# A change to a kernel

A Trainium2 kernel in Tile. Each change is traced through the code before it is run; then its result is given, and at the end why.

## The inputs

From the reference program:

~~~python
D_MODEL = 1024
BATCH = 1
SEQ = 512
DEPTH = 1
CHUNK = 64
N_HEADS = 16
N_KV_HEADS = 4
HEAD_DIM = 64
WINDOW = 128
WINDOW_CHUNKS = WINDOW // CHUNK
N_BUCKETS = 32
MAX_DISTANCE = 128
LRU_WIDTH = D_MODEL
LRU_BLOCKS = 16
LRU_BLOCK = LRU_WIDTH // LRU_BLOCKS
CONV_WIDTH = 4
LRU_C = 8.0
D_FF = 2816
RMS_EPS = 1e-6
Q_W = N_HEADS * HEAD_DIM
KV_W = N_KV_HEADS * HEAD_DIM
IN_W = Q_W + 2 * KV_W + 2 * LRU_WIDTH
N_BRANCHES = 2
NEG_INF = -1e30
kernel_name = "hybrid_rglru_swa_sink_macaron"
_drawn_inputs = setup_inputs
def setup_inputs(seed: int = 0) -> dict:
    key = jax.random.key(seed)
    ks = jax.random.split(key, 32)
    f32 = jnp.float32
    L, D = DEPTH, D_MODEL
    def nrm(k, shape, scale):
        return jax.random.normal(k, shape, f32) * scale
    def gain(k):
        return 1.0 + 0.05 * jax.random.normal(k, (L, D), f32)
    a0 = jax.random.uniform(ks[10], (L, LRU_WIDTH), f32, 0.9, 0.999)
    return {
        "x": jax.random.normal(ks[0], (BATCH, SEQ, D), f32),
        "ffn1_pre_g": gain(ks[1]),
        "ffn1_w1": nrm(ks[2], (L, D, D_FF), D ** -0.5),
        "ffn1_w3": nrm(ks[3], (L, D, D_FF), D ** -0.5),
        "ffn1_w2": nrm(ks[4], (L, D_FF, D), D_FF ** -0.5),
        "ffn1_post_g": gain(ks[5]),
        "mix_pre_g": gain(ks[6]),
        "w_in": nrm(ks[7], (L, D, IN_W), D ** -0.5),
        "conv_w": nrm(ks[8], (L, CONV_WIDTH, LRU_WIDTH), CONV_WIDTH ** -0.5),
        "conv_b": nrm(ks[9], (L, LRU_WIDTH), 0.02),
        "rg_a_w": nrm(ks[11], (L, LRU_BLOCKS, LRU_BLOCK, LRU_BLOCK), LRU_BLOCK ** -0.5),
        "rg_a_b": nrm(ks[12], (L, LRU_WIDTH), 0.1),
        "rg_x_w": nrm(ks[13], (L, LRU_BLOCKS, LRU_BLOCK, LRU_BLOCK), LRU_BLOCK ** -0.5),
        "rg_x_b": nrm(ks[14], (L, LRU_WIDTH), 0.1),
        "lru_lambda": jnp.log(a0) - jnp.log1p(-a0),
        "w_lru_out": nrm(ks[15], (L, LRU_WIDTH, D), LRU_WIDTH ** -0.5),
        "attn_sinks": nrm(ks[16], (L, N_HEADS), 0.5),
        "rel_bias": nrm(ks[17], (N_BUCKETS, N_HEADS), 0.5),
        "w_attn_out": nrm(ks[18], (L, Q_W, D), Q_W ** -0.5),
        "w_gate": nrm(ks[19], (L, D, N_BRANCHES * D), D ** -0.5),
        "b_gate": nrm(ks[20], (L, N_BRANCHES * D), 0.1),
        "w_o": nrm(ks[21], (L, D, D), D ** -0.5),
        "mix_post_g": gain(ks[22]),
        "ffn2_pre_g": gain(ks[23]),
        "ffn2_w1": nrm(ks[24], (L, D, D_FF), D ** -0.5),
        "ffn2_w3": nrm(ks[25], (L, D, D_FF), D ** -0.5),
        "ffn2_w2": nrm(ks[26], (L, D_FF, D), D_FF ** -0.5),
        "ffn2_post_g": gain(ks[27]),
    }
def setup_inputs(seed=0):
    import zlib
    import numpy as np
    out = dict(_drawn_inputs(seed))
    spreads = {}
    factors = {'rg_a_b': 3.773, 'attn_sinks': 8.0, 'ffn2_post_g': 3.935}
    for name, (base, spread) in spreads.items():
        noise = np.random.default_rng([zlib.crc32(name.encode()), seed]).standard_normal(out[name].shape)
        drawn = base * np.exp(spread * noise) if base else spread * noise
        out[name] = __import__('jax').numpy.asarray(drawn.astype(out[name].dtype))
    for name, factor in factors.items():
        out[name] = (out[name] * factor).astype(out[name].dtype)
    return out
~~~

## The kernel

This version passes the check below. Parts that the changes do not touch are left out, as marked.

~~~python
from contextlib import ExitStack
import numpy as np
import concourse.bass as bass
import concourse.tile as tile
from concourse import mybir
from concourse._compat import with_exitstack
from concourse.masks import make_identity
F32 = mybir.dt.float32
F32R = mybir.dt.float32r
AF = mybir.ActivationFunctionType
ALU = mybir.AluOpType
P = 128
SEQ = 512
D = 1024
KT = D // P
D_FF = 2816
FT = D_FF // P
NT = SEQ // P
N_HEADS = 16
# ... lines 20 to 22 left out
EPS = 1e-6
# ... lines 24 to 40 left out
def hybrid_layer(ctx: ExitStack, tc: tile.TileContext, a: dict, out: bass.AP):
    nc = tc.nc
    act, dve, pool, pe, sp = nc.scalar, nc.vector, nc.gpsimd, nc.tensor, nc.sync
    cp = ctx.enter_context(tc.tile_pool(name="cp", bufs=1))
# ... lines 45 to 48 left out
    def slot(shape, dt=F32, name="s"):
        uid[0] += 1
        return sb.tile(shape, dt, tag="slot", name=f"{name}_{uid[0]}")
    def bank(name="ps"):
        uid[0] += 1
        return pp.tile([P, 512], F32, tag="ps", name=f"{name}_{uid[0]}")
    def small(w, name="m", bufs=4):
        uid[0] += 1
        return sm.tile([P, w], F32, tag=f"sm{w}", name=f"{name}_{uid[0]}", bufs={1: 11, 4: 12}.get(w, bufs))
    def f32(ap):
        return ap.bitcast(F32)
# ... lines 60 to 65 left out
    veps = cp.tile([P, NT], F32, name="veps")
    cp.tile([P, 168], F32, name="gap")
    sm.tile([P, 240], F32, name="gap2", bufs=1)
    uT = cp.tile([P, 2, KT, SEQ], F32R, name="uT")
    h = {}
    h_scr = tc.dram_tile([NT, P, D], F32, name="h_scr")
    def h_load(src):
        for t in range(NT):
# ... lines 74 to 81 stand in the diff
            order.extend([(na, i), (nb, i)])
        for i in range(n, FT, 2):
# ... lines 84 to 90 stand in the diff
    order += [("wq", 0), ("wq", 1)]
    paired.update(range(len(order), len(order) + 8))
    order += [("xg", i) for i in range(8)]
    att_units = [("wq", 2), ("lru", 0), ("wq", 3), ("lru", 1), ("wq", 4), ("wq", 5), ("lru", 2), ("lru", 3)]
    att_units += [("wq", 6), ("lru", 4), ("wq", 7), ("lru", 5), ("lru", 6), ("lru", 7)]
    att_units += [("wg", i) for i in range(8, WGP)]
    order += att_units
    paired.update(range(len(order), len(order) + 16 - WGP))
    order += [("wg", i) for i in range(WGP, 16)]
# ... lines 100 to 106 stand in the diff
    def dma_one(k):
        if k not in loaded:
            nm, i = order[k]
            raws[k] = slot([P, D], name=f"raw_{nm}{i}")
            sp.dma_start(out=raws[k], in_=a[nm][i * P : (i + 1) * P, :])
            loaded.add(k)
    def dma_to(n):
        while st["dma"] < min(n, len(order)):
            dma_one(st["dma"])
            st["dma"] += 1
    def split_dma(r, src, shape=(P, D), hi=None):
        lo = slot(list(shape), F32R, name="wlo")
        if hi is None:
            hi = slot(list(shape), F32R, name="whi")
            act.activation(hi, r, AF.Copy)
        act.activation(lo, r, AF.Copy, scale=-1.0)
        pool.dma_start(out=lo, in_=src, accum_op=ALU.add)
        return hi, lo
    def split_to(n):
        while st["split"] < min(n, len(order)) and st["split"] not in paired:
            k = st["split"]
            dma_to(k + 1)
            r = raws.pop(k)
            if order[k] in BY_DMA:
                nm, i = order[k]
                pairs[k] = split_dma(r, a[nm][i * P : (i + 1) * P, :])
            else:
                hi = slot([P, D], F32R, name="whi")
                lo = slot([P, D], F32R, name="wlo")
                if order[k] in BY_POOL:
                    pool.tensor_copy(hi, r)
                else:
                    act.activation(hi, r, AF.Copy)
                dve.tensor_tensor(out=lo, in0=r, in1=f32(hi), op=ALU.subtract)
                pairs[k] = (hi, lo)
            st["split"] += 1
    def get(nm, i, ahead=2, rawahead=3):
        k = st["get"]
        assert order[k] == (nm, i), (order[k], nm, i)
        dma_to(k + 1 + ahead)
        split_to(k + 1 + ahead)
        dma_to(st["split"] + rawahead)
        st["get"] += 1
        return pairs.pop(k)
    due = []
    now = [0]
    def later(n, fn, rank=1):
        uid[0] += 1
        due.append((now[0] + n, rank, uid[0], fn))
    def point(flush=False):
        now[0] += 1
        while True:
            first = min((d[0] for d in due), default=None)
            if first is None or (first > now[0] and not flush):
                return
            item = min(d for d in due if d[0] == first) if flush else min((d for d in due if d[0] <= now[0]), key=lambda d: d[1:])
            due.remove(item)
            item[3]()
    def split2(hi, lo, src):
        act.activation(hi, src, AF.Copy)
        dve.tensor_tensor(out=lo, in0=src, in1=f32(hi), op=ALU.subtract)
    def mm_feat(ps, w, c0=0, c1=SEQ, xh=None, xl=None, ks=range(KT)):
# ... lines 169 to 178 left out
    def unit(nm, i, **kw):
        w = get(nm, i)
        ps = bank("f")
        mm_feat(ps, w, **kw)
        return ps
    def mm_tok(acc, x, t, w, first, last, ns=(0, 1)):
        wh, wl = w
        c = slice(t * P, (t + 1) * P)
        for n in ns:
            s = slice(n * 512, (n + 1) * 512)
            pe.matmul(acc[n], x[:, 0, c], wh[:, s], start=first, stop=False)
            pe.matmul(acc[n], x[:, 0, c], wl[:, s], start=False, stop=False)
            pe.matmul(acc[n], x[:, 1, c], wh[:, s], start=False, stop=last)
    NEWT = -0.5 * D**0.5
    class Rstd2:
        def first(self, ss, eps=D * EPS):
            self.b, self.v, self.r, self.e, self.r2 = (small(1, x) for x in ("b", "v", "r", "e", "r2"))
            dve.tensor_scalar(out=self.b, in0=ss[:, 0:1], scalar1=eps, scalar2=None, op0=ALU.add)
        def root(self, ss):
            act.activation(self.r, ss[:, 1:2], AF.Abs_reciprocal_sqrt, bias=self.b)
            dve.tensor_scalar(out=self.v, in0=ss[:, 1:2], scalar1=self.b, scalar2=None, op0=ALU.add)
        def value(self):
            dve.tensor_scalar(out=self.e, in0=self.r, scalar1=self.v, scalar2=self.r, op0=ALU.mult, op1=ALU.mult)
            dve.tensor_scalar(out=self.r2, in0=self.e, scalar1=-3.0, scalar2=self.r, op0=ALU.add, op1=ALU.mult)
            return self.r2
    def rstd4(s4):
        v, r, e, r2 = (small(NT, x) for x in ("v", "r", "e", "r2"))
        dve.tensor_scalar(out=v, in0=s4, scalar1=D * EPS, scalar2=None, op0=ALU.add)
# ... lines 207 to 209 left out
        dve.scalar_tensor_tensor(out=r2, in0=e, scalar=-3.0, in1=r, op0=ALU.add, op1=ALU.mult)
        dve.tensor_scalar(out=veps, in0=v, scalar1=EPS, scalar2=None, op0=ALU.mult)
        return r2
    def bcast(name):
        t = slot([P, D], name=f"bc_{name}")
# ... lines 215 to 226 stand in the diff
            if n:
                rs.root(ss)
            else:
                rs.first(ss, eps)
        r = rs.value()
        if mid:
            mid()
        if last:
            cs = [slice(0, 512), slice(512, 768), slice(768, D)]
        for n, c in enumerate(cs):
# ... lines 237 to 243 stand in the diff
        rs = Rstd2()
        def half(n, c):
            act.activation(junk[:, c], h[t][:, c], AF.Square, accum_out=ss[:, n : n + 1])
# ... lines 247 to 253 stand in the diff
        rs.root(ss)
        r = rs.value()
        dve.scalar_tensor_tensor(out=hg[:, :512], in0=ht[:, :512], scalar=r, in1=gpre[:, :512], op0=ALU.mult, op1=ALU.mult)
        act.activation(hg[:, 512:], hg[:, 512:], AF.Copy, scale=r)
        return hg
    def transpose_mm(hg):
        banks = []
        for half in range(2):
            ps = bank("tr")
            for k in range(4):
                kk = half * 4 + k
                pe.transpose(ps[:, k * P : (k + 1) * P], hg[:, kk * P : (kk + 1) * P], ident)
            banks.append(ps)
        return banks
    def transpose_out(banks, t, xf=None, parts=(0, 1)):
        c = slice(t * P, (t + 1) * P)
        for half, ps in enumerate(banks):
            ks = slice(half * 4, half * 4 + 4)
            v = ps.rearrange("p (k c) -> p k c", k=4)
            if 0 in parts:
                act.activation(uT[:, 0, ks, c], v, AF.Copy)
            if 1 in parts:
                dve.tensor_tensor(out=uT[:, 1, ks, c], in0=v, in1=f32(uT[:, 0, ks, c]), op=ALU.subtract)
        if xf:
            transpose_xf(banks, t, xf)
    def transpose_xf(banks, t, xf, halves=(0, 1)):
        for half in halves:
# ... lines 281 to 287 stand in the diff
        def accs(t):
# ... lines 289 to 314 stand in the diff
        gpost = bcast(gpost_name)
        gpre = bcast(gpre_name) if gpre_name else None
        if gpre_name:
            pool.tensor_scalar(out=gpre, in0=gpre, scalar1=NEWT, scalar2=None, op0=ALU.mult)
        us, trs = {}, {}
        ep = lambda t: D * EPS if eps is None else eps[:, t : t + 1]
        split_to(st["get"] + len(first))
        dma_to(st["split"] + 2)
# ... lines 323 to 334 stand in the diff
            if t >= 1:
# ... lines 336 to 342 stand in the diff
            return
        t = NT - 1
        ws, bs = [], []
        def start(ks=range(KT)):
            i = len(bs)
            ws.append(get(*first[i], ahead=len(first) - 1 - i, rawahead=2))
            bs.append(bank("f"))
            if i < len(first) - 1:
                mm_feat(bs[i], ws[i], 0, 256, ks=ks)
        def between():
            transpose_out(trs[t - 1], t - 1, parts=(0,))
            transpose_xf(trs[t - 2], t - 2, xf, (0,))
# ... lines 355 to 361 stand in the diff
        start(range(1))
        trs[t] = transpose_mm(us[t])
        transpose_out(trs[t], t)
        transpose_xf(trs[t - 1], t - 1, xf)
        transpose_xf(trs[t], t, xf)
        if then:
            then()
        k0, k1 = range(KT // 2), range(KT // 2, KT)
        mm_feat(bs[2], ws[2], 0, 256, ks=k0[1:])
        start()
        get_ahead()
        mm_feat(bs[0], ws[0], 256, 512)
        mm_feat(bs[1], ws[1], 256, 512)
        mm_feat(bs[2], ws[2], 256, 512, ks=k0)
        mm_feat(bs[2], ws[2], ks=k1)
        mm_feat(bs[3], ws[3])
        return bs
# ... lines 379 to 402 stand in the diff
        for k in range(4):
            s = slice(k * P, (k + 1) * P)
            xh, xl = x(0, k), x(1, k)
            first = k == 0 and not more
            pe.matmul(ps, wh[:, s], xh, start=first, stop=False, skip_group_check=True)
            pe.matmul(ps, wl[:, s], xh, start=False, stop=False, skip_group_check=True)
            pe.matmul(ps, wh[:, s], xl, start=False, stop=k == 3, skip_group_check=True)
        if mark:
# ... lines 411 to 424 stand in the diff
            self.ready.add((m, i))
            k = self.k0 + 2 * m
            if i == 0:
                if k not in loaded or k + 1 not in loaded:
                    self.raws(m)
                s12, s34 = slot([P, 2 * QH], name="S12"), slot([P, 2 * QH], name="S34")
                self.w[m] = {"r": (raws.pop(k), raws.pop(k + 1)), "s": (s12, s34)}
            W = self.w[m]
            (ra, rb), (s12, s34) = W["r"], W["s"]
            a11, a12, a21, a22 = ra[:, :QH], ra[:, QH:], rb[:, :QH], rb[:, QH:]
            def both(src, w=2 * QH):
                hi = slot([P, w], F32R, name="whi")
                lo = slot([P, w], F32R, name="wlo")
                split2(hi, lo, src)
                return hi, lo
            def halves(p, a, b):
                W[a] = p[0][:, :QH], p[1][:, :QH]
                W[b] = p[0][:, QH:], p[1][:, QH:]
            def sums34(e):
                e.tensor_tensor(out=s34[:, QH:], in0=a12, in1=s12[:, QH:], op=ALU.subtract)
                e.tensor_tensor(out=s34[:, :QH], in0=a11, in1=a21, op=ALU.subtract)
            if i == 0:
                e = eng or pool
                e.tensor_tensor(out=s12[:, :QH], in0=a21, in1=a22, op=ALU.add)
                e.tensor_tensor(out=s12[:, QH:], in0=s12[:, :QH], in1=a11, op=ALU.subtract)
                if self.R is None:
                    sums34(e)
            elif i == 1:
                halves(both(ra), "a11", "a12")
            elif i == 2:
                if self.R is not None:
                    sums34(dve)
                halves(both(s12), "s1", "s2")
            elif i == 3:
                halves(both(s34), "s3", "s4")
            elif i == 4:
                t = slot([P, 2, QH], F32R, name="w22")
                split2(t[:, 0, :], t[:, 1, :], a22)
                W["a22"] = t[:, 0, :], t[:, 1, :]
            if all((m, x) in self.ready for x in range(5)):
                del W["r"], W["s"]
        def run(self, tail, hooks={}):
# ... lines 467 to 469 left out
            last = silu = lambda: None
            for n, (nm, f) in enumerate(self.jobs):
                W = self.w.pop(n)
                first = nm == self.na
                tmp = slot([P, 4, 256], name="ct")
                q1, q5, u, v = (tmp[:, i, :] for i in range(4))
# ... lines 476 to 478 left out
                bu, bx, bc = (bank("c")[:, :256] for _ in range(3))
# ... lines 480 to 494 left out
                if n == len(self.jobs) - 1:
# ... lines 496 to 498 left out
                self.prep(n + 1, 2)
                def c11():
                    mm_s(W["a12"], X["b21"], bc)
                    del W["a11"], W["a12"]
                    dve.tensor_tensor(out=c[:, 0, :256], in0=bc, in1=q1, op=ALU.add)
                if n < len(self.jobs) - 1:
                    c11()
                mm_s(W["s4"], X["b22"], bx, True)
                dve.tensor_tensor(out=c[:, 0, 256:], in0=bx, in1=u, op=ALU.add)
                self.prep(n + 1, 3)
                silu()
                silu = lambda: None
                mm_s(W["s3"], X["t3"], bu, True)
                del W["s3"], W["s4"]
                act.activation(v, bu, AF.Copy)
                dve.tensor_tensor(out=c[:, 1, 256:], in0=v, in1=q5, op=ALU.add)
                if n == len(self.jobs) - 1:
                    tail()
# ... lines 517 to 524 stand in the diff
                def last(W=W, bu=bu, c=c, f=f, first=first):
                    mm_s(W.pop("a22"), X["t4"], bu, True)
                    if first and self.R is not None:
                        act.activation(c[:, 1, :256], bu, AF.Copy)
                        dve.tensor_tensor(out=c, in0=c, in1=self.R, op=ALU.mult)
                        return lambda: act.activation(c, c, AF.Silu)
                    if first:
                        act.activation(c[:, 1, :256], bu, AF.Silu)
                        act.activation(c[:, 0, :], c[:, 0, :], AF.Silu)
# ... lines 534 to 541 stand in the diff
            X, end = self.X, len(self.jobs) - 1
            assert st["get"] == st["split"] == self.k0, (st, self.k0)
            st["get"] = st["split"] = self.k0 + 2 * len(self.jobs)
            self.raws(2)
            last = mult = parts = lambda: None
            gelu = lambda v: act.activation(v, v, AF.Gelu_apprx_tanh)
            for n, (nm, f) in enumerate(self.jobs):
                W = self.w.pop(n)
                tmp = slot([P, 4, 256], name="ct")
                q1, q5, u, v = (tmp[:, i, :] for i in range(4))
                c = slot([P, 2, SEQ], name="cc")
                bu, bx, bc = (bank("c")[:, :256] for _ in range(3))
                mm_s(W["a11"], X["b11"], bu)
                act.activation(q1, bu, AF.Copy)
                mm_s(W["s1"], X["t1"], bx)
                act.activation(q5, bx, AF.Copy)
                self.prep(n + 1, 1)
                between(n)
                last()
                mm_s(W["s2"], X["t2"], bu, True)
                act.activation(u, bu, AF.Copy)
                mult()
                self.prep(n + 1, 2)
# ... lines 565 to 585 left out
                def last(W=W, bu=bu, c=c):
# ... lines 587 to 599 left out
    class GatePairs(Pairs):
        def run(self, gz, bias, tail):
# ... lines 602 to 604 left out
            last = lambda: None
            for n, (nm, f) in enumerate(self.jobs):
                W = self.w[n]
                tmp = slot([P, 4, 256], name="ct")
                q1, q5, u, v = (tmp[:, i, :] for i in range(4))
                c = gz[f // 2] = slot([P, 2, SEQ], name="g")
                bu, bx, bc = (bank("c")[:, :256] for _ in range(3))
# ... lines 612 to 645 left out
                def last(W=W, bu=bu, c=c, gate=gate):
# ... lines 647 to 658 left out
    def load_w(u, kp):
        nm, i = order[u]
        c = slice(kp * 2 * P, (kp + 1) * 2 * P)
        sp.dma_start(out=raw3[u][:, c], in_=a[nm][i * P : (i + 1) * P, c])
    warm = slot([P, 256], F32R, name="warm")
    pool.memset(f32(warm), 0.0)
    psw = bank("w")
    for _ in range(WARM):
# ... lines 667 to 673 left out
    sp.dma_start(out=vec, in_=a["vec"])
    for kp in range(KT // 2):
# ... lines 676 to 678 left out
            load_x(2 * kp)
        load_w(1, kp)
        load_w(2, kp)
        if kp:
# ... lines 683 to 689 stand in the diff
    dma_to(NS + 3)
    dma_one(pairs_a.k0)
    dma_one(pairs_a.k0 + 1)
    make_identity(nc, ident)
    ones = slot([P, P], F32R, name="ones")
    pool.memset(f32(ones), 1.0)
    ps = [bank("f") for _ in range(NS)]
    def split_first(u, kp):
        c = slice(kp * 2 * P, (kp + 1) * 2 * P)
        hi, lo = pair3[u]
        split2(hi[:, c], lo[:, c], raw3[u][:, c])
    for k in range(KT):
# ... lines 702 to 705 left out
        act.activation(uT[:, 0, k, :], xk, AF.Copy, scale=g)
        dve.scalar_tensor_tensor(out=uT[:, 1, k, :], in0=xk, scalar=g, in1=f32(uT[:, 0, k, :]), op0=ALU.mult, op1=ALU.subtract)
# ... lines 708 to 710 left out
        s_ = slice(k * P, (k + 1) * P)
        for (hi, lo), p_ in zip(pair3, ps):
# ... lines 713 to 718 left out
    def scaled(k):
        for th in range(2):
            act.activation(xg[k // 4, th][:, k % 4, :], xts[k // 2][:, k % 2, th * 256 : th * 256 + 256], AF.Copy,
                           scale=vec[:, V_G1 + k : V_G1 + k + 1])
# ... lines 723 to 756 left out
    def bias_parts():
        t, u = oh
        n = NREL + 1
        hi, lo = u[:, n : n + N_HEADS], u[:, n + N_HEADS :]
# ... lines 761 to 763 left out
    def bias_rows():
        pse = bank("e")
        hi, lo, u = oh
# ... lines 767 to 799 left out
    def uview(hh, th):
        return lambda e, k: uT[:, e, 4 * hh + k, th * 256 : th * 256 + 256]
    def pair_view(p):
        return lambda e, k: p[e][:, k, :]
    def to_slots(src):
        p = slot([P, 4, 256], F32R, name="Xh"), slot([P, 4, 256], F32R, name="Xl")
        split2(p[0], p[1], src)
        return pair_view(p)
    def to_uT(src, hh, th):
        v = [uT[:, e, 4 * hh : 4 * hh + 4, th * 256 : th * 256 + 256] for e in range(2)]
        split2(v[0], v[1], src)
        return uview(hh, th)
    def single(nm, i, ahead):
        w = get(nm, i, ahead=ahead)
        ps.append(bank("f"))
        mm_feat(ps[-1], w)
    gates = {}
    def gate(f):
        gates[f] = slot([P, 2, SEQ], name="sw")
# ... lines 819 to 825 stand in the diff
        if f not in kept:
            kept[f] = slot([P, 2, SEQ], name="kept")
        act.activation(kept[f][:, i, :], ps[u], AF.Copy)
    def gate_kept(f):
        t = kept[f]
        dve.tensor_tensor(out=t[:, 0, :], in0=t[:, 0, :], in1=Rb[:, 0, :], op=ALU.mult)
# ... lines 832 to 839 stand in the diff
        (1, lambda: t_sum(0)), (1, lambda: t_split(0)), (2, lambda: t_sum(1)),
        (3, lambda: P_(0, 0, dve)), (3, lambda: t_split(1)), (3, squares), (4, root),
        (5, lambda: P_(0, 1)), (5, lambda: t_sum(2)), (6, factor), (6, lambda: gate(0)), (7, lambda: swiglu(0)), (6, lambda: dma_to(pairs_a.k0 + 4)),
        (7, lambda: t_sum(3)), (7, lambda: t_split(2)), (8, lambda: P_(0, 2)), (7, lambda: gate(1)), (8, lambda: swiglu(1)),
        (9, lambda: P_(0, 3)), (9, lambda: P_(0, 4)), (10, lambda: t_split(3)), (10, lambda: P_(1, 0, dve)),
        *((2 * u - 3, lambda u=u: keep(u)) for u in range(2 * NG, 2 * NC1 - 1)),
    ):
        later(n, fn)
    for k in range(4):
        scaled(k)
    split_to(NS + 2)
    for k in range(4, KT):
        scaled(k)
    xts.clear()
    for u, ahead in zip(order[NS : 2 * NC1], [1] * (2 * NC1 - NS - 1) + [0]):
        single(*u, ahead)
    point(True)
    xg.clear()
    tg.clear()
# ... lines 859 to 877 stand in the diff
            v = a[nm].rearrange("(i two) p q -> two p i q", two=2)
            for par, c in enumerate(cs):
                pool.dma_start(out=r[64 * par : 64 * par + 64, :, c : c + 64], in_=v[par])
        hi = slot([P, KT, P], F32R, name="rghi")
        lo = slot([P, KT, P], F32R, name="rglo")
        act.activation(hi, r, AF.Copy)
        dve.tensor_tensor(out=lo, in0=r, in1=f32(hi), op=ALU.subtract)
        return hi, lo
# ... lines 886 to 890 left out
    def conv(ps, i):
        s0 = slot([P, 2, SEQ], name="xc_t")
        lru[i] = s0
        xc = s0[:, 0, :]
        act.activation(xc, ps, AF.Identity, scale=vcol(V_CW, 24 + i), bias=vcol(V_CB, i))
        for sh in (1, 2, 3):
            dve.scalar_tensor_tensor(
                out=xc[:, sh:], in0=ps[:, : SEQ - sh], scalar=vcol(V_CW, 8 * (3 - sh) + i),
                in1=xc[:, sh:], op0=ALU.mult, op1=ALU.add)
    def rg_gates(i):
# ... lines 901 to 903 left out
        xs = slot([P, 2, SEQ], F32R, name="xcs")
# ... lines 905 to 919 left out
        two = (rg_wait.pop(i - 1), me)
# ... lines 921 to 932 left out
        act.activation(e, t, AF.Exp, scale=cneg[:, i : i + 1], bias=cneg[:, i : i + 1])
        act.activation(t, t, AF.Tanh, scale=chalf[:, i : i + 1], bias=chalf[:, i : i + 1])
# ... lines 935 to 941 left out
        act.activation(t, t, AF.Sqrt, scale=0.25)
# ... lines 943 to 966 left out
    for n, (key, o_) in enumerate((("t1", (0, 0)), ("t3", (0, 1)), ("t2", (1, 1)), ("t4", (1, 0)))):
        later(T_AT[0][n], lambda key=key, o_=o_: t_hi(key, xf[o_]), 3)
        later(T_AT[1][n], lambda key=key, o_=o_: t_lo(key, xf.pop(o_)), 3)
    for i, p in enumerate(PREP_AT):
        later(p, lambda i=i: pairs_g.prep(0, i), 3)
    later(PREP_1, lambda: pairs_g.prep(1, 0), 3)
    for n, p in enumerate(RAW_AT):
        later(p, lambda n=n: [dma_one(pairs_g.k0 + 2 * n + j) for j in range(2)], 3)
    lru, scans = {}, []
    for i, p in enumerate(CONV_AT):
        later(p, lambda i=i: conv(xr_ps[i], i))
    for i, p in enumerate(RG_AT):
        later(p, lambda i=i: rg_gates(i))
    for i in range(8):
        later(DECAY_AT[i], lambda i=i: rg_decay(i), 3)
        later(SCAN_AT[i], lambda i=i: rg_scan(i), 4)
# ... lines 983 to 991 left out
        ps = unit("wg", i)
        later(1, lambda i=i, ps=ps: gate_out(i, ps))
# ... lines 994 to 1006 left out
        ps = unit("wk", i)
        later(1, lambda i=i, ps=ps: k_out(i, ps))
# ... lines 1009 to 1014 left out
        ps = bank("v")
# ... lines 1016 to 1023 left out
        later(1, lambda t=t, o=o: v_out(t, o))
# ... lines 1025 to 1035 left out
        ps = unit("wq", i)
        later(1, lambda i=i, ps=ps: q_out(i, ps))
# ... lines 1038 to 1053 left out
    def att_s(g, j):
        n = 256 if j else 128
        k0 = (j - 1) * P if j else 0
# ... lines 1057 to 1070 left out
        def scores():
            for x in range(4):
                dve.tensor_tensor_reduce(
                    out=pt[:, x, b0:256], in0=pss[x // 2][:, (x % 2) * 256 : (x % 2) * 256 + n], in1=BT[g][:, x, b0:256],
                    scale=1.0, scalar=sk[:, x : x + 1], op0=ALU.add, op1=ALU.max, accum_out=m[:, x : x + 1])
# ... lines 1076 to 1097 left out
        for ps, kt in zip(pss, kts):
            for x in range(4):
                pe.transpose(ps[:, x * P : (x + 1) * P], pt[:, x, kt * P : (kt + 1) * P], ident)
        def out():
            for ps, kt in zip(pss, kts):
                split2(PH[:, kt, :], PL[:, kt, :], ps)
        later(ATT_LAG[3], out)
        later(ATT_LAG[4], lambda: att_o(g, j, PH, PL, kts))
    def att_o(g, j, PH, PL, kts):
# ... lines 1107 to 1109 left out
        ps = bank("o")
# ... lines 1111 to 1116 left out
        def out():
            both = slot([P, 768], name="o")
            lo = both[0:64, :512]
            if j % 2:
                dve.tensor_copy(lo, ps[64:128, :])
            else:
                act.activation(lo, ps[64:128, :], AF.Copy)
            o = both[:, 512:].rearrange("p (a q) -> p a q", a=2)
            hi_, lo_ = (x.rearrange("p (pr par q) -> p pr par q", pr=2, par=2) for x in (ps[0:64, :], lo))
            for par, r0 in ((0, 0), (1, 64)):
                dve.tensor_tensor(out=o[r0 : r0 + 64, :, :], in0=hi_[:, :, par, :], in1=lo_[:, :, par, :], op=ALU.add)
            later(1, lambda: split(o))
        def split(o):
# ... lines 1130 to 1144 left out
        later(p, lambda i=i: pairs_m.prep(0, i), 4)
    for n, p in enumerate(GRAW_AT):
        later(p, lambda n=n: dma_one(pairs_m.k0 + n), 3)
    for n, p in enumerate(TB_AT):
        later(p, lambda n=n: t_back(f"t{n + 1}"), 3)
    for n in range(len(steps)):
        later(1 + int(n * ATT_STEP) + (n >= 4), lambda n=n: emit_step(n))
    for nm, i in att_units:
        w = w_first or get(nm, i)
        w_first = None
        ps = bank("f")
# ... lines 1156 to 1179 left out
    hid, tn = Hidden(), []
    X2 = {"b11": uview(0, 0), "b21": uview(1, 0), "b22": uview(1, 1)}
    pairs_b = Pairs(("w1b", "w3b"), NC2, FT, X2, hid)
    dma_one(pairs_b.k0)
    dma_one(pairs_b.k0 + 1)
    for i, at_ in enumerate((2, 5, 7, 9, 11)):
        later(at_, lambda i=i: pairs_b.prep(0, i))
    for i in range(8):
        if i:
            w = get("wao", i)
        ps = bank("f")
        mm_feat(ps, w, xh=xh, xl=xl)
        later(1, lambda i=i, ps=ps: mg_out(i, ps))
    del xh, xl, OH, OL, KS, QS, BT
    h_load([h_scr[t] for t in range(NT)])
    xf = {(hh, th): slot([P, 4, 256], name="xf") for hh in range(2) for th in range(2)}
    def operands():
        act.activation(small(4, "tiny")[:, 0:1], vec[:, 0:1], AF.Silu)
        t = [slot([P, 4, 256], name="T") for _ in range(4)]
        tn.extend(t)
        dve.tensor_tensor(out=t[0], in0=xf[0, 1], in1=xf[0, 0], op=ALU.subtract)
        X2["t1"] = to_slots(t[0])
        dve.tensor_tensor(out=t[1], in0=xf[1, 1], in1=t[0], op=ALU.subtract)
        X2["t2"] = to_slots(t[1])
        pool.tensor_tensor(out=t[2], in0=xf[1, 1], in1=xf[0, 1], op=ALU.subtract)
# ... lines 1205 to 1222 stand in the diff
ATT_STEP = 2.2
ATT_LAG = (1, 1, 4, 1, 3, 1)
RG_LAG = 2
DECAY_AT = (9, 10, 13, 14, 17, 18, 21, 22)
# ... lines 1227 to 1232 left out
NSLOT = 42
WGP = 14
GP_AT = ((0, 36), (1, 38), (2, 39), (3, 40), (4, 42))
GRAW_AT = (29, 30)
# ... lines 1237 to 1244 stand in the diff
def _cols(w):
    k, f = w.shape
    return np.ascontiguousarray(w.reshape(k // P, P, f // P, P).transpose(2, 1, 0, 3)).reshape(-1, k)
def _chan(v):
    return v.reshape(-1, P).T
def kernel(**inputs):
# ... lines 1251 to 1253 left out
    x = i["x"].reshape(SEQ, D)
    w_in = i["w_in"][0]
    wv = w_in[:, 1280:1536].reshape(2, 4, P, 256).transpose(0, 2, 1, 3).reshape(2 * P, D)
# ... lines 1257 to 1264 left out
    host = {
        "x": x, "xT": x.T, "vec": vec, "onehot": _onehot(), "rel_bias": i["rel_bias"],
        "w1a": _cols(i["ffn1_w1"][0]), "w3a": _cols(i["ffn1_w3"][0]), "w2a": i["ffn1_w2"][0],
# ... lines 1268 to 1288 left out
~~~

## The check

Each version is built for the chip and then run in the instruction-level simulator with its race detector on. The run must end, and the outputs must be finite and agree with the reference within bounds. A version can fail by a data race, a semaphore race, a deadlock, NaN or inf, wrong values, a read of memory that it has not written, or a refusal by the build. The simulator fills memory that was never written with NaN and refuses most reads of bytes that still belong to an earlier tile. Tile gives a tile its slot at its first write; tiles of one tag take their slots in the order in which the code first writes them, while other ready work may be reordered; a deadlock over slots is found when the kernel is built. The race detector takes semaphore waits and drains, with what follows from them, as order. Queue order serves between TensorE's matmuls and transposes, except in the row-tile case below; on another engine it does not order a compute instruction's write after an earlier compute instruction's read, whatever the distance. It also counts as data races, when nothing orders them, two engines on one PSUM bank and 32-partition quadrant, reads included; two matmuls from different row tiles of one tiling mode into one bank and quadrant; and two Pool instructions in which different Q7 cores both read or both write the same 16 partitions, the cores being counted from each operand's start partition. A wait on an engine's compute instruction covers its earlier compute instructions. Most reads of SBUF or PSUM bytes last written under another tensor's name are refused, padding included.

## Change 1, to the kernel above

~~~diff
--- before.py
+++ after.py
@@ -74,8 +74,8 @@
             h[t] = slot([P, D], name="h")
             sp.dma_start(out=h[t], in_=src[t])
     order = []
-    def want(name, n):
-        order.extend((name, i) for i in range(n))
+    def want(name, n, first=0):
+        order.extend((name, i) for i in range(first, n))
     paired = set()
     def want_ffn(na, nb, n):
         for i in range(n):
@@ -84,7 +84,7 @@
             paired.update(range(len(order), len(order) + 4))
             order.extend([(na, i), (na, i + 1), (nb, i), (nb, i + 1)])
     want_ffn("w1a", "w3a", NC1)
-    want("w2a", FT)
+    want("w2a", FT, SF)
     order += [("xr", i) for i in range(8)]
     order += [("wg", i) for i in range(8)]
     order += [("wk", 0), ("wk", 1), ("wv", 0), ("wv", 1)]
@@ -100,7 +100,7 @@
     order += [("wao", i) for i in range(8)]
     want("wo", 8)
     want_ffn("w1b", "w3b", NC2)
-    want("w2b", FT)
+    want("w2b", FT, SF)
     st = {"dma": 0, "split": 0, "get": 0}
     raws, pairs = {}, {}
     loaded = set()
@@ -215,12 +215,16 @@
         src = a[name]
         pool.dma_start(out=t, in_=bass.AP(tensor=src.tensor, offset=src.offset, ap=[[0, P], [1, D]]))
         return t
-    def post_norm(acc, t, gpost, scale, dst, after=None, last=False, eps=D * EPS, mid=None):
+    def post_norm(acc, t, gpost, scale, dst, after=None, last=False, eps=D * EPS, mid=None, part=None):
         ss = small(2, "ss")
         fg = slot([P, D], name="fg")
         junk = slot([P, D], name="junk")
         cs = [slice(n * 512, (n + 1) * 512) for n in range(2)]
         rs = Rstd2()
+        if part:
+            for n, o in enumerate(part):
+                dve.tensor_tensor(out=o, in0=acc[n], in1=o, op=ALU.add)
+            acc = part
         for n, c in enumerate(cs):
             act.activation(junk[:, c], acc[n], AF.Square, accum_out=ss[:, n : n + 1])
             dve.scalar_tensor_tensor(out=fg[:, c], in0=acc[n], scalar=scale, in1=gpost[:, c], op0=ALU.mult, op1=ALU.mult)
@@ -237,7 +241,7 @@
             dve.scalar_tensor_tensor(out=dst[:, c], in0=fg[:, c], scalar=r, in1=h[t][:, c], op0=ALU.mult, op1=ALU.add)
             if after:
                 after(n, c)
-    def norms(acc, t, gpost, scale, gpre, spill, eps, mid=None):
+    def norms(acc, t, gpost, scale, gpre, spill, eps, mid=None, part=None):
         hg = slot([P, D], name="hg")
         junk = slot([P, D], name="junk")
         ss = small(2, "ss")
@@ -247,7 +251,7 @@
             if n:
                 rs.first(ss)
                 dve.tensor_tensor(out=hg[:, c], in0=h[t][:, c], in1=gpre[:, c], op=ALU.mult)
-        post_norm(acc, t, gpost, scale * NEWT, h[t], half, eps=eps, mid=mid)
+        post_norm(acc, t, gpost, scale * NEWT, h[t], half, eps=eps, mid=mid, part=part)
         ht = h[t]
         if spill:
             sp.dma_start(out=h_scr[t], in_=h.pop(t))
@@ -281,7 +285,7 @@
             ps = banks[half]
             v = ps.rearrange("p (k c) -> p k c", k=4)
             act.activation(xf[half, t // 2][:, :, (t % 2) * P : (t % 2 + 1) * P], v, AF.Copy)
-    def tok_gemm(nm, xs, n, R, gpost_name, scale, gpre_name, first, x_to=None, xf=None, spill=False, then=None, eps=None):
+    def tok_gemm(nm, xs, n, R, gpost_name, scale, gpre_name, first, x_to=None, xf=None, spill=False, then=None, eps=None, pre=None):
         F = n - R
         acc = {}
         w = {}
@@ -289,26 +293,29 @@
             if t not in acc:
                 acc[t] = [bank("acc"), bank("acc")]
             return acc[t]
-        pre = min(2, F)
         x_to = x_to or (lambda k: None)
-        for k in range(pre):
-            x_to(k + 1)
-            w[k] = get(nm, k, ahead=pre - k + 1)
         if pre:
+            pre.run()
+        else:
+            both = min(2, F)
+            for k in range(both):
+                x_to(k + 1)
+                w[k] = get(nm, k, ahead=both - k + 1)
             for tt in ((0, 1), (2, 3)):
-                for k in range(pre):
+                for k in range(both):
                     for t in tt:
                         mm_tok(accs(t), xs[k], t, w[k], k == 0, False)
                         if t % 2:
                             point()
-        for k in range(pre, F):
-            x_to(k + 2)
-            w[k] = get(nm, k, ahead=2 + (R - 2) * (k + 1) // F)
-            for t in range(NT):
-                mm_tok(accs(t), xs[k], t, w[k], k == 0, False)
-                if t % 2:
-                    point()
+            for k in range(both, F):
+                x_to(k + 2)
+                w[k] = get(nm, k, ahead=2 + (R - 2) * (k + 1) // F)
+                for t in range(NT):
+                    mm_tok(accs(t), xs[k], t, w[k], k == 0, False)
+                    if t % 2:
+                        point()
         point(True)
+        part = pre.part if pre else lambda t: None
         for k in range(F, n):
             x_to(k + 1)
             w[k] = get(nm, k, ahead=max(0, n - 1 - k), rawahead=2)
@@ -323,12 +330,12 @@
         for t in range(NT):
             for ns in ((0,), (1,)):
                 for k in range(F, n):
-                    mm_tok(accs(t), xs[k], t, w[k], k == 0, k == n - 1, ns)
+                    mm_tok(accs(t), xs[k], t, w[k], k == (F if pre else 0), k == n - 1, ns)
             if not gpre_name:
                 o = slot([P, D], name="o")
                 def store(nn, c, t=t, o=o):
                     sp.dma_start(out=out[t * P : (t + 1) * P, c], in_=o[:, c])
-                post_norm(acc[t], t, gpost, scale * NEWT, o, store, t == NT - 1)
+                post_norm(acc[t], t, gpost, scale * NEWT, o, store, t == NT - 1, part=part(t))
                 continue
             if t == NT - 1:
                 break
@@ -336,7 +343,7 @@
                 trs[t - 1] = transpose_mm(us[t - 1])
             if t == NT - 2:
                 transpose_out(trs[t - 1], t - 1)
-            us[t] = norms(acc[t], t, gpost, scale, gpre, spill, ep(t))
+            us[t] = norms(acc[t], t, gpost, scale, gpre, spill, ep(t), part=part(t))
             if t == 1:
                 transpose_out(trs[t - 1], t - 1, xf)
         if not gpre_name:
@@ -355,7 +362,7 @@
         start(range(3))
         trs[t - 1] = transpose_mm(us[t - 1])
         mm_feat(bs[0], ws[0], 0, 256, ks=range(3, KT))
-        us[t] = norms(acc[t], t, gpost, scale, gpre, spill, ep(t), between)
+        us[t] = norms(acc[t], t, gpost, scale, gpre, spill, ep(t), between, part(t))
         transpose_out(trs[t - 1], t - 1, parts=(1,))
         transpose_xf(trs[t - 2], t - 2, xf, (1,))
         start()
@@ -379,24 +386,133 @@
     def get_ahead():
         split_to(st["get"] + 2)
         dma_to(st["split"] + 3)
-    def silu_mul(ps1, ps3, t=None):
+    def silu_mul(ps1, ps3, t=None, out=None):
         t = t or slot([P, 2, SEQ], name="sw")
+        out = t[:, 1, :] if out is None else out
         act.activation(t[:, 0, :], ps1, AF.Silu)
-        dve.tensor_tensor(out=t[:, 1, :], in0=ps3, in1=t[:, 0, :], op=ALU.mult)
-        return t[:, 1, :]
+        dve.tensor_tensor(out=out, in0=ps3, in1=t[:, 0, :], op=ALU.mult)
+        return out
     class Hidden:
         def __init__(self):
-            self.f, self.t, self.done = [], {}, 0
+            self.f, self.t, self.done, self.eo = {}, {}, SF, {}
+        def place(self, f, own=None):
+            if f >= SF:
+                return own
+            g = f // 4
+            if g not in self.eo:
+                self.eo[g] = [slot([P, 2, SEQ], name="hEO") for _ in range(2)]
+            return self.eo[g][f % 2][:, f // 2 % 2, :]
         def to(self, n):
-            while self.done < min(n, len(self.f)):
-                assert self.f[self.done] is not None
+            while self.done < n and self.done in self.f:
                 hT = slot([P, 2, SEQ], F32R, name="hT")
-                split2(hT[:, 0, :], hT[:, 1, :], self.f[self.done])
-                self.f[self.done] = None
+                split2(hT[:, 0, :], hT[:, 1, :], self.f.pop(self.done))
                 self.t[self.done] = hT
                 self.done += 1
         def __getitem__(self, k):
             return self.t[k]
+    class Halves:
+        GS = (1, 2, 3, 0)
+        LOADS = (("b11", 0), ("b11", 1), ("b12", 0), ("b11", 2), ("b12", 1), ("b11", 3), ("b12", 2), ("b12", 3),
+                 *((b, i) for b in ("b22", "b21") for i in range(4)))
+        PRODUCTS = (("b11", 0, 0), ("b12", 0, 1), ("b12", 0, 1), ("b21", 1, 0), ("b11", 0, 0), ("b22", 1, 0), ("b21", 1, 1))
+        NAMES = ("m1", "m5", "m6", "m2", "m7", "m3", "m4")
+        def __init__(self, nm, hid, hooks):
+            self.nm, self.hid, self.hooks = nm, hid, hooks
+            self.raw, self.ops, self.loaded, self.ready = {}, {}, 0, 0
+            self.bank, self.c = {}, {}
+        def load(self, n):
+            while self.loaded < min(n, len(self.LOADS)):
+                b, i = self.LOADS[self.loaded]
+                g = self.GS[i]
+                r = self.raw[b, i] = slot([P, 2, 512], name=f"raw_{self.nm}")
+                src = a[self.nm]
+                row = (4 * g + int(b[1]) - 1) * P
+                sp.dma_start(out=r, in_=bass.AP(
+                    tensor=src.tensor, offset=src.offset + row * D + 512 * (int(b[2]) - 1), ap=[[D, P], [2 * P * D, 2], [1, 512]]))
+                self.loaded += 1
+        def x(self, i, odd, half):
+            return self.hid.eo[self.GS[i]][odd][:, :, half * 256 : half * 256 + 256]
+        def sums(self, m, i):
+            T = lambda o, p, q, op, e=pool: e.tensor_tensor(out=self.raw[o, i], in0=self.raw[p, i], in1=self.raw[q, i], op=op)
+            S = lambda o, p, q, op, e: e.tensor_tensor(out=self.x(i, *o), in0=self.x(i, *p), in1=self.x(i, *q), op=op)
+            if m == "first":
+                T("b12", "b12", "b11", ALU.subtract)
+                S((0, 1), (0, 1), (1, 1), ALU.add, dve)
+            elif m == "m5":
+                T("b12", "b22", "b12", ALU.subtract)
+                S((0, 1), (0, 1), (0, 0), ALU.subtract, dve)
+            elif m == "m6":
+                T("b11", "b12", "b11", ALU.subtract)
+                S((0, 0), (1, 1), (0, 1), ALU.subtract, dve)
+            elif m == "m2":
+                S((1, 0), (1, 0), (0, 1), ALU.subtract, pool)
+                T("b21", "b21", "b12", ALU.subtract)
+        def prep(self, n):
+            while self.ready < min(n, 28):
+                u = self.ready
+                self.ready += 1
+                m, i = u // 4, u % 4
+                self.load(min(u + 9, 16))
+                b, odd, half = self.PRODUCTS[m]
+                hi, lo = (slot([P, 2, 512], F32R, name=x) for x in ("whi", "wlo"))
+                if u < 3:
+                    xs = slot([P, 2, 2, 256], F32R, name="hx")
+                else:
+                    xs = uT[:, :, (u + 1) % 8, :].rearrange("p e (j c) -> p e j c", j=2)
+                src = self.raw[b, i]
+                act.activation(hi, src, AF.Copy)
+                if (m, i) in LO_DMA:
+                    act.activation(lo, src, AF.Copy, scale=-1.0)
+                    pool.dma_start(out=lo, in_=src, accum_op=ALU.add)
+                xsrc = self.x(i, odd, half)
+                act.activation(xs[:, 0, :, :], xsrc, AF.Copy)
+                if (m, i) not in LO_DMA:
+                    dve.tensor_tensor(out=lo, in0=src, in1=f32(hi), op=ALU.subtract)
+                dve.tensor_tensor(out=xs[:, 1, :, :], in0=xsrc, in1=f32(xs[:, 0, :, :]), op=ALU.subtract)
+                self.ops[u] = hi, lo, xs
+                self.sums(self.NAMES[m], i)
+                if m == 0:
+                    self.sums("first", i)
+        def unit(self, u):
+            m = u // 4
+            key = "bu" if self.NAMES[m] in ("m1", "m6", "m7", "m4") else "bx" if self.NAMES[m] in ("m5", "m3") else "bc"
+            start = key not in self.bank
+            if start:
+                self.bank[key] = [bank("hw") for _ in range(2)]
+            hi, lo, xs = self.ops.pop(u)
+            for j in range(2):
+                for t, ps in enumerate(self.bank[key]):
+                    c = slice(t * P, (t + 1) * P)
+                    first = start and j == 0
+                    pe.matmul(ps, xs[:, 0, j, c], hi[:, j, :], start=first, stop=False, skip_group_check=True)
+                    pe.matmul(ps, xs[:, 0, j, c], lo[:, j, :], start=False, stop=False, skip_group_check=True)
+                    pe.matmul(ps, xs[:, 1, j, c], hi[:, j, :], start=False, stop=u % 4 == 3, skip_group_check=True)
+        def out(self, m):
+            copy, add = {"m1": ("q1", "bu"), "m5": ("q5", "bx"), "m6": ("u", "bu"), "m4": ("v", "bu")}, {
+                "m2": ("q1", "bc"), "m7": ("q5", "bu"), "m3": ("u", "bx")}
+            if m in copy:
+                k, b = copy[m]
+                self.c[k] = slot([P, 2, 512], name="hc")
+                for t, ps in enumerate(self.bank[b]):
+                    act.activation(self.c[k][:, t, :], ps, AF.Copy)
+            else:
+                k, b = add[m]
+                for t, ps in enumerate(self.bank[b]):
+                    o = self.c[k][:, t, :]
+                    dve.tensor_tensor(out=o, in0=ps, in1=o, op=ALU.add)
+        def part(self, t):
+            return [self.c[k][:, t % 2, :] for k in (("q1", "u"), ("v", "q5"))[t // 2]]
+        def run(self):
+            for u in range(28):
+                self.prep(u + 4)
+                for fn in self.hooks.get(u, ()):
+                    fn()
+                self.unit(u)
+                if u % 4 == 3:
+                    later(2, lambda m=self.NAMES[u // 4]: self.out(m), 0)
+                point()
+            self.raw.clear()
+            self.hid.eo.clear()
     QH = 4 * P
     def mm_s(wa, x, ps, more=False, mark=True):
         wh, wl = wa
@@ -411,14 +527,16 @@
             point()
     class Pairs:
         def __init__(self, names, f0, f1, X, hid=None, R=None):
-            self.R = R
+            self.R, self.more = R, None
             self.jobs = [(nm, f) for f in range(f0, f1, 2) for nm in names]
             self.na, self.X, self.hid = names[0], X, hid
             self.k0 = order.index((self.na, f0))
             self.w, self.c1, self.ready = {}, {}, set()
         def raws(self, m):
-            k = self.k0 + 2 * len(self.jobs)
-            dma_to(min(self.k0 + 2 * m + 2, k) + max(0, m + 1 - len(self.jobs)))
+            k, more = self.k0 + 2 * len(self.jobs), max(0, m + 1 - len(self.jobs))
+            dma_to(min(self.k0 + 2 * m + 2, k) + (0 if self.more else more))
+            if self.more and more:
+                self.more(2 * more)
         def prep(self, m, i, eng=None):
             if m >= len(self.jobs) or (m, i) in self.ready:
                 return
@@ -517,8 +635,10 @@
                     c11()
                 if not first:
                     c1 = self.c1[f]
-                    dve.tensor_tensor(out=c1[:, 0, :], in0=c1[:, 0, :], in1=c[:, 0, :], op=ALU.mult)
-                    dve.tensor_tensor(out=c1[:, 1, 256:], in0=c1[:, 1, 256:], in1=c[:, 1, 256:], op=ALU.mult)
+                    to = self.hid.f
+                    to.update((f + i, self.hid.place(f + i, c1[:, i, :])) for i in range(2))
+                    dve.tensor_tensor(out=to[f], in0=c1[:, 0, :], in1=c[:, 0, :], op=ALU.mult)
+                    dve.tensor_tensor(out=to[f + 1][:, 256:], in0=c1[:, 1, 256:], in1=c[:, 1, 256:], op=ALU.mult)
                 self.prep(n + 1, 4)
                 self.prep(n + 2, 0)
                 self.raws(n + 3)
@@ -534,8 +654,7 @@
                         act.activation(c[:, 1, 256:], c[:, 1, 256:], AF.Silu)
                     else:
                         c1 = self.c1.pop(f)
-                        dve.tensor_tensor(out=c1[:, 1, :256], in0=bu, in1=c1[:, 1, :256], op=ALU.mult)
-                        self.hid.f += [c1[:, 0, :], c1[:, 1, :]]
+                        dve.tensor_tensor(out=self.hid.f[f + 1][:, :256], in0=bu, in1=c1[:, 1, :256], op=ALU.mult)
             last()
     class GeluPairs(Pairs):
         def run(self, scans, yh, yl, tail, between):
@@ -683,7 +802,6 @@
             load_x(2 * kp + 1)
     dma_to(NS + 2)
     hid, X1 = Hidden(), {}
-    hid.f = [None] * NC1
     Rb = slot([P, 2, SEQ], name="Rb")
     pairs_a = Pairs(("w1a", "w3a"), NC1, FT, X1, hid, Rb)
     h_load([a["x"][t * P : (t + 1) * P, :] for t in range(NT)])
@@ -819,7 +937,7 @@
         dve.tensor_tensor(out=gates[f][:, 0, :], in0=ps[2 * f], in1=Rb[:, 0, :], op=ALU.mult)
     def swiglu(f):
         t = gates.pop(f)
-        hid.f[f] = silu_mul(t[:, 0, :], ps[2 * f + 1], t)
+        hid.f[f] = silu_mul(t[:, 0, :], ps[2 * f + 1], t, hid.place(f))
     kept = {}
     def keep(u):
         f, i = u // 2, u % 2
@@ -832,8 +950,8 @@
         act.activation(t[:, 0, :], t[:, 0, :], AF.Silu)
     def swiglu_kept(f):
         t = kept.pop(f)
-        dve.tensor_tensor(out=t[:, 1, :], in0=t[:, 0, :], in1=t[:, 1, :], op=ALU.mult)
-        hid.f[f] = t[:, 1, :]
+        hid.f[f] = hid.place(f)
+        dve.tensor_tensor(out=hid.f[f], in0=t[:, 0, :], in1=t[:, 1, :], op=ALU.mult)
     X1.update((b, uview(*q)) for b, q in (("b11", (0, 0)), ("b21", (1, 0)), ("b22", (1, 1))))
     P_ = pairs_a.prep
     for n, fn in (
@@ -859,19 +977,25 @@
     late = {(0, 1): [lambda: keep(2 * NC1 - 1)], (1, 1): [bias_in], (2, 3): [bias_parts], (3, 1): [bias_rows]}
     for i in range(P // 16):
         late[4 + i, 1] = [lambda i=i: bias_spread(i)]
-    def w2_ahead():
-        hid.to(hid.done + 1)
-        split_to(st["split"] + 1)
-    pairs_a.run(w2_ahead, late)
+    for f in range(NG, NC1):
+        late[12 + 2 * (f - NG), 3] = [lambda f=f: gate_kept(f)]
+        late[13 + 2 * (f - NG), 3] = [lambda f=f: swiglu_kept(f)]
+    def tail_hooks(hid):
+        def some(n):
+            hid.to(n)
+            split_to(st["get"] + n - SF)
+        return {u: [lambda n=n: (dma_to(st["get"] + n - SF + 1), some(n))] for u, n in zip((16, 18, 20, 22, 24, 26), range(SF + 1, FT + 1))}
+    h.clear()
+    half = Halves("w2a", hid, tail_hooks(hid))
+    half.hooks.setdefault(12, []).append(lambda: h_load([a["x"][t * P : (t + 1) * P, :] for t in range(NT)]))
+    pairs_a.more = half.load
+    pairs_a.run(lambda: half.prep(half.ready + 1), late)
     X1 = pairs_a = late = None
-    for f in range(NG, NC1):
-        later(1, lambda f=f: gate_kept(f))
-        later(3, lambda f=f: swiglu_kept(f))
     later(10, softplus)
     xf = {(hh, th): slot([P, 4, 256], name="xf") for hh in range(2) for th in range(2)}
     bs = tok_gemm(
-        "w2a", hid, FT, RF, "ffn1_post_g", 0.5, "mix_pre_g", [("xr", i) for i in range(4)], hid.to, xf=xf, spill=True, eps=veps)
-    hid = None
+        "w2a", hid, FT, RF, "ffn1_post_g", 0.5, "mix_pre_g", [("xr", i) for i in range(4)], hid.to, xf=xf, spill=True, eps=veps, pre=half)
+    hid = half = None
     def rg_load():
         r = slot([P, KT, P], name="rgraw")
         for nm, cs in (("rg_a_w", (0, 64)), ("rg_x_w", (64, 0))):
@@ -1205,18 +1329,21 @@
         pairs_b.prep(1, 0)
     bs = tok_gemm(
         "wo", mg, KT, RO, "mix_post_g", 1.0, "ffn2_pre_g",
-        [("w1b", 0), ("w3b", 0), ("w1b", 1), ("w3b", 1)], xf=xf, then=operands)
+        [("w1b", 0), ("w3b", 0), ("w1b", 1), ("w3b", 1)], xf=xf, spill=True, then=operands)
     dve.tensor_tensor(out=tn[3], in0=xf[1, 0], in1=tn[1], op=ALU.subtract)
     xf.clear()
-    hid.f.append(silu_mul(bs[0], bs[1]))
+    hid.f[0] = silu_mul(bs[0], bs[1], out=hid.place(0))
     X2["t3"] = to_slots(tn[2])
-    hid.f.append(silu_mul(bs[2], bs[3]))
+    hid.f[1] = silu_mul(bs[2], bs[3], out=hid.place(1))
     del bs
     late = {(0, 1): [lambda: X2.update(t4=to_uT(tn[3], 0, 1)), tn.clear]}
     pairs_b.prep(1, 1)
-    pairs_b.run(w2_ahead, late)
+    half = Halves("w2b", hid, tail_hooks(hid))
+    half.hooks.setdefault(12, []).append(lambda: h_load([h_scr[t] for t in range(NT)]))
+    pairs_b.more = half.load
+    pairs_b.run(lambda: half.prep(half.ready + 1), late)
     X2 = pairs_b = None
-    tok_gemm("w2b", hid, FT, RF, "ffn2_post_g", 0.5, None, [], hid.to)
+    tok_gemm("w2b", hid, FT, RF, "ffn2_post_g", 0.5, None, [], hid.to, pre=half)
 CONV_AT = (0, 1, 2, 4, 5, 6, 8, 10)
 RG_AT = (3, 5, 7, 9, 11, 13, 15, 17)
 WARM = 18
@@ -1237,8 +1364,10 @@
 TB_AT = (34, 35, 36, 37)
 BY_DMA = {("wg", i) for i in range(2)}
 BY_POOL = {("wg", i) for i in range(2, 8)} | {("wk", 0), ("wk", 1)}
-RF = 7
+SF = 16
+RF = FT - SF
 RO = 6
+LO_DMA = {(m, i) for m in range(1, 7) for i in (1, 3)}
 NC1 = 4
 NG = 2
 NC2 = 2
~~~

### Trace

1. The hunks in order.
- `want` gains `first`. `w2a` and `w2b` enter `order` only from index SF=16, six blocks each.
- `post_norm` and `norms` gain `part`: two SBUF halves to which the PSUM `acc` is added in place.
- `tok_gemm` gains `pre`. With it, `pre.run()` replaces the k < F loops, and `start` is set at k == F.
- `silu_mul` gains `out`. `Hidden` becomes a dict with `eo` tiles, two per group of four f.
- The new `Halves` makes seven Winograd products over f 0..15, in tag "slot", `uT` and six "ps" banks.
- `Pairs` gets `more` and writes into placed tiles.
- The callers gain late hooks, `h.clear()`, reloads of `h`, and a spill in the "wo" gemm.
- RF becomes 6, and LO_DMA is added.

2. Does the block indexing agree? `place(f)` gives `eo[f//4][f%2][:, f//2%2, :]`, so f = 4g+2j+odd. `load` uses `row = (4 * g + int(b[1]) - 1) * P` with a middle step of `2 * P * D`, so b1x holds blocks 4g and 4g+2, and b2x holds 4g+1 and 4g+3. `unit` pairs `xs[:, 0, j, c]` with `hi[:, j, :]`, the same j. The last row is (12+1)·128+256+127 = 1664+383 = 2047, inside 2816. Agreed.

3. Is the algebra right? Let A11=x(0,0), A12=x(odd,0), A21=x(even,1), A22=x(odd,1).
- After m1: b12=T1=B12−B11 and (0,1)=S1=A21+A22. m5 = S1·T1.
- After m5: b12=T2=B22−T1 and S2=S1−A11. m6 = S2·T2.
- After m6: b11=T2−B11=B22−B12=T3 and (0,0)=A22−S2=A11−A21=S3.
- m2 = A12·B21. After it, S4=A12−S2 and b21=B21−T2=−T4.
- m7 = S3·T3, m3 = S4·B22, m4 = −A22·T4.

Bank bu takes m1, m6, m7, m4 in turn; bx takes m5 then m3; bc takes m2. Then q1=P1+P2=C11. u=(P1+P6)+(P5+P3)=C12. q5=P5+(P1+P6+P7)=C22. v=P1+P6+P7−P4=C21. `part` returns (q1,u) for t 0,1 and (v,q5) for t 2,3. All four quadrants are right.

4. Is each bank read before the next product adds to it? m1 ends at u=3, and `later(2, ...)` fires at the point after unit 4; m6 starts at unit 8. m6's copy comes after unit 12 and m7 starts at 16. m7's add comes after unit 20 and m4 starts at 24. m5's copy comes after unit 8 and m3 starts at 20. m4's copy is caught at the latest by `point(True)`. `start=first` holds only on a bank's first matmul (j == 0), which clears the written-bits of the whole 2 KiB bank; each bank holds one region, so nothing else is lost. This matches what the Trainium skill's PSUM page says of `first_mm`, and adding after a read is allowed there.

5. Are six "hw" banks plus the `acc` banks too many? `self.bank` keeps references, and `acc` keeps eight in the passing code while `bank("tr")` is also taken. Releases follow the last access, not the Python reference. After the m4 copy all six are free, and `accs(t)` takes two per t.

6. Are the operands loaded and written in time? `prep` at u loads u+9 pieces: at u=0 that includes (b12,0), which "first" needs. At u=4 it is 13, including (b22,0) for m5's sum; at u=7 it is 16. For x, u=0,1,2 read groups 1,2,3 (f 4..15), finished several jobs before `tail`. u=3 reads group 0; f=2,3 come from `late` keys (13,3) and (15,3) of 18 jobs, and the bias keys end at (11,1), so no key is overwritten. In the second layer f=0,1 come from `silu_mul(... out=hid.place(...))` and f=2,3 from the first two jobs. Every half of f+1 is written: `[:, 256:]` in the body, `[:, :256]` in `last`.

7. Does `xs` in `uT` destroy operands of `Pairs`? u<3 use slots. u=3 takes index 4, which is b21's and b22's memory; if a tail call reached it, c11 would read wrong data. One tail call is printed; lines 496 to 498 are left out and may hold others. `run` prepares u=3 itself at `self.prep(u + 4)`, after the final `last()`. The guard `u < 3` covers three tail calls. Inside `run`, u and u+8 share an index, and u+8 is prepared at step u+5 or so, after unit u.

8. Is the in-place overwriting of raw and x safe? For (m,i) in LO_DMA, `pool.dma_start(out=lo, in_=src, accum_op=ALU.add)` reads `src` before `sums` writes it; Tile waits for the DMA. Casting and accumulation both need the GpSimd queue by the Trainium skill's DMA page, and that is the queue used. lo = src − hi results, as in `split_dma`. Pool touches SBUF only, every operand starts at partition 0, and the DVE adds have at most one PSUM input.

9. Do 42 slots suffice in `Halves.run`?
- u=0: 12 raw + 8 eo + 8 hi/lo + 3 hx + 3 tiles for f 16..21 = 34.
- u=8: 16+8+8+3, with q1 and q5, = 37.
- u=12: b12 is gone, so 12+8+8+3, 4 h, 3 hc = 38.
- u=20: 4 raw, 4 eo, 8, 4 h, 3 hc, 3 hT, 2, 6 weights, 1 raw = 35.
- u=26: 4+4+3+6+12+1 = 30.

At the printed tail in `Pairs`: 3 weight slots, 3 temporaries, 8 eo, 2 hidden and, in the first layer, 2 of `X["t4"]` = 18, plus at most 20 of `Halves`.

10. Do they suffice in the first `norms`? Before: 7 hT + 14 weights + 4 h + 2 gains + 8 next weights + 2 raws = 37, plus fg, junk, hg = 40. Now 6+12+4+2+8+2+4 hc = 38, plus 3 = 41. The two junk tiles do not overlap, since the second is first written in `after`, past both squares. It fits with one to spare, unless left-out code holds two further slots there. At t=1, h[0] is gone. The second layer has no `gpre` and no next weights.

11. Is `h` right after its early release? Layer one reloads `a["x"]`, the same bytes. Layer two: norms writes h[t], then `sp.dma_start(out=h_scr[t], in_=h.pop(t))` stores it while `ht` still serves `hg`. The hook at u=12 reads `h_scr` back after those writes, ordered by Tile through the DRAM tile.

12. Do the `order` counters agree? `get` asserts order[k]==(nm,16), and `want(...,SF)` starts there. The hooks give n=17..22 with `split_to(get+1..6)`, and `hid.to` starts at `done`=SF. In `mm_tok`, k == F starts the group when `pre` is set, and k == 0 for "wo".

13. No fault is found. The riskiest new access is the `xs` write into `uT` beside the last job of `Pairs`, closed by `if u < 3` and by u=3 being prepared only in `run`. What remains is slot space in left-out code around the first `norms`, where the margin shrank by one. The forecast is a pass.

Verdict before the run: it passes the check (chance of passing: 80 in 100).

### Result

The version passed the check. It also gave the right result on a Trainium2 chip.

## Why change 1 passed

A near version read memory that it had not written, or went out of bounds:

~~~text
RuntimeError: Attempt to read data for sbuf tensor hEO_103_482 (id: 84) accessed memory that's potentially conflicting with
  - wlo_32_281 (line 51, id: 41)
~~~

From that version to this one:

~~~diff
--- before.py
+++ after.py
@@ -331,5 +331,5 @@
             for ns in ((0,), (1,)):
                 for k in range(F, n):
-                    mm_tok(accs(t), xs[k], t, w[k], k == 0, k == n - 1, ns)
+                    mm_tok(accs(t), xs[k], t, w[k], k == (F if pre else 0), k == n - 1, ns)
             if not gpre_name:
                 o = slot([P, D], name="o")
@@ -978,4 +978,7 @@
     for i in range(P // 16):
         late[4 + i, 1] = [lambda i=i: bias_spread(i)]
+    for f in range(NG, NC1):
+        late[12 + 2 * (f - NG), 3] = [lambda f=f: gate_kept(f)]
+        late[13 + 2 * (f - NG), 3] = [lambda f=f: swiglu_kept(f)]
     def tail_hooks(hid):
         def some(n):
@@ -989,7 +992,4 @@
     pairs_a.run(lambda: half.prep(half.ready + 1), late)
     X1 = pairs_a = late = None
-    for f in range(NG, NC1):
-        later(1, lambda f=f: gate_kept(f))
-        later(3, lambda f=f: swiglu_kept(f))
     later(10, softplus)
     xf = {(hh, th): slot([P, 4, 256], name="xf") for hh in range(2) for th in range(2)}
~~~

The pass could most easily have broken at group 0 of the hidden operand. Unit u=3 has `self.GS[3]` = 0 and reads `eo[0][0][:, :, 0:256]`, so it covers f=0 and f=2. `run` prepares it in its first trip through `self.prep(u + 4)`, before any `point()` of `run`.

`hid.place(2)` is that second half of the tile. Its writer is `swiglu_kept(2)`, now hooked at `late` key (13, 3). f=3 is written from key (15, 3). There are 18 jobs, numbered 0 to 17, so both precede `half.run`.

In the near version, both `swiglu_kept` writers were queued with `later(3, ...)` after `pairs_a.run`, and the `gate_kept` calls before them with `later(1, ...)`. They could fire only at a later point, while the first trip already read the tile. The `hEO` slot still held bytes written as `wlo`, and the message names exactly that pair. Tile orders a read only after writes that come earlier in the code. The code and the message together decide the case.

The `k == (F if pre else 0)` edit is a separate need. Without it k runs from 16 and no matmul of the group clears the written-bits, and the Trainium skill's PSUM page says such a group may add to stale data. That consequence was not run in isolation.

The trace in hindsight. Step 6 decided it: it set unit u=3's read of group 0 against the `late` keys (13,3) and (15,3), found 18 jobs and saw no key overwritten. Step 12 closed the start flag at k == F. Step 13 ranked the `xs` write into `uT` as riskiest, whereas the near version broke at step 6's access. Recounted, the slot sums 34, 37, 38, 35, 30 and 41 hold. Steps 7, 9 and 10 lean on left-out lines, and step 5 on a guess about releases. The pass settles the doubts over further tail calls, the six banks and the one-slot margin for the check, and the chip run gave the right result.

To carry over. When a consumer is moved ahead of a gemm and reads whole grouped tiles, find the writer of each sub-tile, including those queued by `later`, and check that its firing point comes before the first read in code order.
